# A change to a kernel

A Trainium2 kernel in raw Bass. Each change is traced through the code before it is run; then its result is given, and at the end why.

## The inputs

From the reference program:

~~~python
D_MODEL = 1024
BATCH = 1
SEQ = 512
DEPTH = 2
CHUNK = 64
N_A = DEPTH - DEPTH // 2
N_B = DEPTH // 2
EPS = 1e-6
DN_HEADS = 8
DN_HEAD_DIM = 128
DN_W = DN_HEADS * DN_HEAD_DIM
DN_CONV = 4
SW_Q_HEADS = 16
SW_KV_HEADS = 2
SW_HEAD_DIM = 64
SW_W = SW_Q_HEADS * SW_HEAD_DIM
SW_KV_W = SW_KV_HEADS * SW_HEAD_DIM
WINDOW = 128
WINDOW_CHUNKS = WINDOW // CHUNK
MEM_LEN = 256
MEM_HEADS = 4
MEM_HEAD_DIM = 128
MEM_W = MEM_HEADS * MEM_HEAD_DIM
D_FF = -(-8 * D_MODEL // (3 * 256)) * 256
A_IN = 4 * DN_W + 2 * DN_HEADS + MEM_W
A_OUT = DN_W + MEM_W
B_IN = SW_W + MEM_W
B_OUT = SW_W + MEM_W
kernel_name = 'yoco_gated_deltanet_swa_sink_alibi_memory'
_drawn_inputs = setup_inputs
def setup_inputs(seed: int = 0) -> dict:
    key = jax.random.key(seed)
    ks = iter(jax.random.split(key, 32))
    f32 = jnp.float32
    def nrm(shape, scale):
        return jax.random.normal(next(ks), shape, f32) * scale
    def gain(shape):
        return 1.0 + 0.02 * jax.random.normal(next(ks), shape, f32)
    x = nrm((BATCH, SEQ, D_MODEL), 1.0)
    mem = nrm((BATCH, MEM_LEN, D_MODEL), 1.0)
    a_norm = gain((N_A, D_MODEL))
    a_w_in = nrm((N_A, D_MODEL, A_IN), D_MODEL ** -0.5)
    a_conv = nrm((N_A, DN_CONV, 3 * DN_W), DN_CONV ** -0.5)
    a_A_log = jnp.log(jax.random.uniform(next(ks), (N_A, DN_HEADS), f32, 1.0, 16.0))
    dt = jnp.exp(jax.random.uniform(next(ks), (N_A, DN_HEADS), f32,
                                    math.log(1e-3), math.log(1e-1)))
    a_dt_bias = dt + jnp.log(-jnp.expm1(-dt))
    a_out_norm = gain((N_A, DN_HEAD_DIM))
    a_w_out = nrm((N_A, A_OUT, D_MODEL), A_OUT ** -0.5)
    kv_norm = gain((D_MODEL,))
    w_kv = nrm((D_MODEL, 2 * SW_KV_W), D_MODEL ** -0.5)
    k_norm = gain((SW_HEAD_DIM,))
    b_norm = gain((N_B, D_MODEL))
    b_w_in = nrm((N_B, D_MODEL, B_IN), D_MODEL ** -0.5)
    b_q_norm = gain((N_B, SW_HEAD_DIM))
    b_sinks = nrm((N_B, SW_Q_HEADS), 0.5)
    b_w_out = nrm((N_B, B_OUT, D_MODEL), B_OUT ** -0.5)
    mem_norm = gain((DEPTH, D_MODEL))
    w_mem_kv = nrm((DEPTH, D_MODEL, 2 * MEM_W), D_MODEL ** -0.5)
    mem_q_norm = gain((DEPTH, MEM_HEAD_DIM))
    mem_k_norm = gain((DEPTH, MEM_HEAD_DIM))
    ffn_norm = gain((DEPTH, D_MODEL))
    w_gate_up = nrm((DEPTH, D_MODEL, 2 * D_FF), D_MODEL ** -0.5)
    w_down = nrm((DEPTH, D_FF, D_MODEL), D_FF ** -0.5)
    return dict(x=x, mem=mem, a_norm=a_norm, a_w_in=a_w_in, a_conv=a_conv, a_A_log=a_A_log,
                a_dt_bias=a_dt_bias, a_out_norm=a_out_norm, a_w_out=a_w_out, kv_norm=kv_norm,
                w_kv=w_kv, k_norm=k_norm, b_norm=b_norm, b_w_in=b_w_in, b_q_norm=b_q_norm,
                b_sinks=b_sinks, b_w_out=b_w_out, mem_norm=mem_norm, w_mem_kv=w_mem_kv,
                mem_q_norm=mem_q_norm, mem_k_norm=mem_k_norm, ffn_norm=ffn_norm,
                w_gate_up=w_gate_up, w_down=w_down)
def setup_inputs(seed=0):
    import zlib
    import numpy as np
    out = dict(_drawn_inputs(seed))
    spreads = {}
    factors = {'a_norm': 3.127,
     'a_out_norm': 5.144,
     'kv_norm': 8.0,
     'k_norm': 8.0,
     'b_norm': 8.0,
     'b_q_norm': 8.0,
     'b_sinks': 8.0,
     'mem_norm': 8.0,
     'mem_q_norm': 8.0,
     'mem_k_norm': 8.0,
     'ffn_norm': 2.828}
    for name, (base, spread) in spreads.items():
        noise = np.random.default_rng([zlib.crc32(name.encode()), seed]).standard_normal(out[name].shape)
        drawn = base * np.exp(spread * noise) if base else spread * noise
        out[name] = __import__('jax').numpy.asarray(drawn.astype(out[name].dtype))
    for name, factor in factors.items():
        out[name] = (out[name] * factor).astype(out[name].dtype)
    return out
~~~

## The kernel

This version passes the check below. Parts that the changes do not touch are left out, as marked.

~~~python
import math
from contextlib import ExitStack
import numpy as np
import concourse.bass as bass
from concourse import mybir
F32 = mybir.dt.float32
F32R = mybir.dt.float32r
ALU = mybir.AluOpType
ACT = mybir.ActivationFunctionType
AX = mybir.AxisListType
P = 128
D_MODEL = 1024
SEQ = 512
MEM_LEN = 256
DN_HEADS = 8
DN_W = DN_HEADS * P
MEM_HEADS = 4
MEM_W = MEM_HEADS * P
SW_HEADS = 16
# ... lines 20 to 23 left out
KT = D_MODEL // P
NT = SEQ // P
MT_ = MEM_LEN // P
CAT = (DN_W + MEM_W) // P
# ... lines 28 to 30 left out
QPB = P // SW_DIM
# ... lines 32 to 35 left out
BLOCK0, TILE0 = {}, {}
_b = _n = 0
for _name, _count in _order:
    BLOCK0[_name], TILE0[_name] = _b, _n
# ... lines 40 to 43 left out
OUT_SUB = (CAT // 2, CAT // 2)
# ... lines 45 to 62 left out
(IDENT, ONES, ONES64, TRIU, NEG_LOWER, LEVEL0) = range(6)
# ... lines 64 to 85 left out
(CQ, CK, CV, SZ, QN, KN, TT, ZZ, AT, MM, PM, DD, EG, VB, KBG, KDEC, E0, E1, EC) = range(19)
WS = 19
def yoco_kernel(nc, x, mem, w_stream, w_out, w_down, w_ba, cols_in, squares_in, dist_in, out):
    with ExitStack() as ctx:
# ... lines 90 to 94 left out
        act_hi = sb("act_hi", [P, KT + CAT, SEQ], F32R)
        act_lo = sb("act_lo", [P, KT + CAT, SEQ], F32R)
# ... lines 97 to 100 left out
        kmem = sb("kmem", [P, 2 * MEM_HEADS, MEM_LEN])
# ... lines 102 to 107 left out
        bank = ctx.enter_context(nc.psum_tensor("bank", [P, 8, 512], F32))
        class S:
# ... lines 110 to 118 left out
            block_used = sem("block_used")
# ... lines 120 to 148 left out
            ba_dve = sem("ba_dve")
# ... lines 150 to 154 left out
            c_ready = sem("c_ready")
            sz_done = sem("sz_done")
# ... lines 157 to 159 left out
            rr_done = sem("rr_done")
            qn_done = sem("qn_done")
            kn_done = sem("kn_done")
# ... lines 163 to 167 left out
            gb_done = sem("gb_done")
            eg_done = sem("eg_done")
            dm_pre = sem("dm_pre")
            dm_done = sem("dm_done")
            kb_done = sem("kb_done")
            vtr_done = sem("vtr_done")
# ... lines 174 to 178 left out
            gg_done = sem("gg_done")
            at_done = sem("at_done")
            mt_done = sem("mt_done")
            z_pre = sem("z_pre")
            z_done = sem("z_done")
            t_tr = sem("t_tr")
            t_done = sem("t_done")
# ... lines 186 to 194 left out
            s_done = sem("s_done")
            o_done = sem("o_done")
            osq = sem("osq")
            oss = sem("oss")
            o_ln = sem("o_ln")
            o_rstd = sem("o_rstd")
            o_t1 = sem("o_t1")
            o_t2 = sem("o_t2")
            o_hi = sem("o_hi")
            o_lo = sem("o_lo")
# ... lines 205 to 208 left out
            mq_n = sem("mq_n")
# ... lines 210 to 218 left out
            mq_lo = sem("mq_lo")
# ... lines 220 to 263 left out
        def due(n):
            return not isinstance(n, int) or n > 0
        def at_once(eng):
            eng.wait_ge(S.consts_loaded, 16)
# ... lines 268 to 276 left out
        def w(i):
            return ws[:, i, :]
        def w4(i):
            return ws[:, i, :].rearrange("p (t c) -> p t c", t=NT)
        def sq(i):
            return sq_c[:, i, :]
        def over_tiles(i):
            return sq_c[:, i:i + 1, :].to_broadcast([P, NT, P])
        def col(name, i=0):
            return cols[:, COLS[name] + i:COLS[name] + i + 1]
        def psum(b, n=512):
            return bank[:, b, 0:n]
        def psum4(b):
            return bank[:, b, :].rearrange("p (t c) -> p t c", t=NT)
        def tt(i, t):
            return ws[:, i, t * P:(t + 1) * P]
        result = ws[:, 0:8, :].rearrange("p (t a) c -> p t (a c)", t=NT)
        STORES = ((0, KT // 2), (KT // 2, KT - 1), (KT - 1, KT))
        D = [2, 3, 4, 5, 6, 7]
# ... lines 296 to 299 left out
        BETA, GG, GCUM, GL, EDEC, NBEG, TMP1, TMP2 = range(8)
        def dn(i):
            return dn_s[:, i, :].rearrange("p (h t) -> p h t", h=DN_HEADS)
        def dn_bcast(i, h):
            return dn(i)[:, h, :].unsqueeze(2).to_broadcast([P, NT, P])
# ... lines 305 to 335 left out
        def _(sp):
# ... lines 337 to 379 left out
            for first, end in STORES:
                sp.wait_ge(S.fin_done, end)
                sp.dma_start(out.rearrange("(t p) d -> p t d", p=P)[:, :, first * P:end * P],
                             result[:, :, first * P:end * P]).then_inc(stored, 16)
            sp.wait_ge(stored, 16 * len(STORES))
        @block.gpsimd
        def _(pool):
            def lower(it, c, width):
                pool.wait_ge(S.hi_done, 4 * it + c + 1)
# ... lines 389 to 395 left out
                for j in range(count // 4 * 4, count):
                    lower(0, b0 + j, subtiles(b0 + j))
# ... lines 398 to 404 stand in the diff
                    o_lower(h - 1)
                pool.wait_ge(S.eg_done, h + 1)
                pool.wait_ge(S.qn_done, h + 1)
                nc.gpsimd.tensor_tensor(w(EG), w(EG), w(QN), ALU.mult).then_inc(S.qd_done, 1)
                if following:
                    for j in range(4):
                        lower(h + 1, BLOCK0["dn"] + j + 2, KT)
# ... lines 412 to 416 left out
            turns(pool, DN_HEADS - 1, lambda h: delta(h, True))
            delta(DN_HEADS - 1, False)
            o_lower(DN_HEADS - 1)
            for j in range(2, MEM_HEADS):
                lower(0, BLOCK0["mq0"] + j, KT)
            for name, count in _order[4:]:
# ... lines 423 to 429 stand in the diff
                for k in ks:
                    wsl = slice(k * P, (k + 1) * P)
                    for m, (wt, at) in enumerate(((w_hi, act_hi), (w_hi, act_lo), (w_lo, act_hi))):
# ... lines 433 to 440 stand in the diff
            def transposes4(dst, source):
                for t in range(NT):
                    mm = nc.tensor.transpose(bank[:, dst, t * P:(t + 1) * P], tt(source, t), sq(IDENT))
                return mm
# ... lines 445 to 510 left out
            def key_sums_dn(h):
                pe.wait_ge(S.sq_done, 2 * h + 1)
                nc.tensor.matmul(psum(D[1]), sq(ONES), w(PM), start=True, stop=True).then_inc(S.ss_done, 1)
            def delta(h, fill):
                if h == 0:
                    key_sums_dn(0)
                pe.wait_ge(S.sq_done, 2 * h + 2)
# ... lines 518 to 523 stand in the diff
                if due(h):
                    pe.wait_ge(S.o_ln, h)
                    pe.wait_ge(S.v_done, NT * h)
# ... lines 527 to 537 stand in the diff
                transposes4(D[5], KN).then_inc(S.ktr_done, 1)
                pe.wait_ge(S.kb_done, h + 1)
# ... lines 540 to 559 stand in the diff
                            mm = nc.tensor.matmul(bank[:, D[3 - g], i * P:(i + 1) * P], tt(MM, t), tt(TT, t),
                                                  start=True, stop=True)
                        mm.then_inc(S.p_mm, 1)
                    fill(10 + 2 * k, 11 + 2 * k)
                    for g in range(2):
# ... lines 565 to 568 left out
                        for i, t in enumerate(half_tiles(g)):
                            if k < LEVELS - 1:
                                nc.tensor.matmul(bank[:, D[4 + g], i * P:(i + 1) * P], tt(ZZ, t), tt(PM, t),
                                                 start=True, stop=True)
                            mm = nc.tensor.matmul(bank[:, D[4 + g], (2 + i) * P:(3 + i) * P], tt(PM, t), tt(ZZ, t),
                                                  start=True, stop=True)
                        mm.then_inc(S.tz_mm, 1)
                    fill(11 + 2 * k, 12 + 2 * k)
                pe.wait_ge(S.tz_done, 12 * h + 12)
                pe.wait_ge(S.kbg_done, h + 1)
# ... lines 579 to 585 stand in the diff
                        pe.wait_ge(S.v_done, n)
# ... lines 587 to 593 stand in the diff
                    mm.then_inc(S.v_mm, 1)
                    o_acc = bank[:, D[5], t * P:(t + 1) * P]
# ... lines 596 to 611 stand in the diff
            pe.wait_ge(S.ba_copied, 1)
            for t in range(NT):
                mm = nc.tensor.transpose(bank[:, D[0], t * 16:(t + 1) * 16], ws[0:16, E1, t * P:(t + 1) * P],
                                         sq_c[0:16, IDENT, 0:16])
# ... lines 616 to 630 left out
            def next_heads(h):
                def fill(first, end):
                    for j in range(first // KT, (end - 1) // KT + 1):
                        proj_dn(h + 1, j, range(max(first - KT * j, 0), min(end - KT * j, KT)))
                return fill
            each_head(lambda h: delta(h, next_heads(h)))
            def mem_project(layer, j, ks):
                name = f"mq{layer}"
                if ks[0] == 0:
                    acc_ready(TILE0[name] + j)
                product(0, BLOCK0[name] + j, KT, 0, lambda k: H_AT[layer] + k, psum(j % 2), True, True, ks=ks)
# ... lines 642 to 656 stand in the diff
                    pe.wait_ge(S.mq_sq, u + 1)
                    if due(u):
                        pe.wait_ge(S.mq_ln, u)
                    nc.tensor.matmul(psum(D[0]), sq(ONES), w(2), start=True, stop=True).then_inc(S.mq_ss, 1)
                def scores(j):
                    u = layer * MEM_HEADS + j
                    pe.wait_ge(S.mq_n, u + 1)
                    if due(u):
# ... lines 665 to 671 stand in the diff
                scores(0)
                for j in range(MEM_HEADS):
# ... lines 674 to 678 left out
                    else:
                        if j + 2 == MEM_HEADS:
                            if layer == 0:
                                pe.wait_ge(S.o_lo, DN_HEADS)
# ... lines 683 to 688 left out
                    for m in range(MT_):
                        for t in range(NT):
                            p_t = ws[:, 4:6, :].rearrange("p a c -> p (a c)")[
                                :, t * MEM_LEN + m * P:t * MEM_LEN + (m + 1) * P]
                            mm = nc.tensor.transpose(bank[:, D[4] + m, t * P:(t + 1) * P], p_t, sq(IDENT))
# ... lines 694 to 699 stand in the diff
                    for m in range(MT_):
                        mm = nc.tensor.matmul(psum(D[1]), vmem[:, u, m * P:(m + 1) * P], w(6 + m),
                                              start=(m == 0), stop=(m == MT_ - 1))
# ... lines 703 to 716 stand in the diff
                    if hidden and first:
                        product(i, c + 1, sub[1], sub[0], act_of, psum(j), False, True, ks=range(sub[1] - 1))
                        pe.wait_ge(S.f_lo, hidden)
                        product(i, c + 1, sub[1], sub[0], act_of, psum(j), False, True, ks=range(sub[1] - 1, sub[1]))
                        return
                    product(i, c + 1, sub[1], sub[0], act_of, psum(j), False, True)
# ... lines 723 to 734 left out
            def turn_result(k):
                pe.wait_ge(S.acc_free, TILE0[LAST] + k + 1)
# ... lines 737 to 846 left out
            for u in range(SW_HEADS // QPB):
                following = u + 1 < SW_HEADS // QPB
# ... lines 849 to 863 left out
        def _(act):
            def a(out_, in_, func, **kw):
                return nc.scalar.activation(out_, in_, func, **kw)
            def upper(it, c):
                b = 4 * it + c
                if isinstance(b, int) and b >= N_BLOCKS:
                    return
                width = subtiles(b if isinstance(b, int) else c + 4) * P
                s = c % RING
                act.wait_ge(raw_loaded[s], 16 * it + 16 * (c // RING) + 16)
                if due(b - RING + 1):
                    act.wait_ge(S.block_used, b - RING + 1)
                a(w_hi[:, s, 0:width], w_raw[:, s, 0:width], ACT.Copy).then_inc(S.hi_done, 1)
# ... lines 877 to 909 left out
            def mem_keys(layer):
                for j in range(MEM_HEADS):
# ... lines 912 to 919 left out
                    act.wait_ge(S.acc_free, TILE0[f"mem{layer}"] + 2 * j + 2)
# ... lines 921 to 932 left out
            a(st[:, 8:12], st[:, 2:6], ACT.Ln, scale=1.0 / D_MODEL, bias=col("eps")).then_inc(S.x_ln, 1)
            act.wait_ge(S.x_ln, 1)
            a(st[:, 8:12], st[:, 8:12], ACT.Exp, scale=-0.5).then_inc(S.x_rstd, 1)
            act.wait_ge(S.x_rstd, 1)
            act.wait_ge(S.x_raw_tr, KT)
            for t in range(NT):
                a(rows(0, t), rows(0, t), ACT.Copy, scale=st[:, 8 + t:9 + t]).then_inc(S.x_scaled, 1)
            act.wait_ge(S.ba_loaded, 16)
            a(ba_w[:, 0, :], w(E0)[:, 0:KT * 16], ACT.Copy).then_inc(S.ba_hi, 1)
            mem_keys(1)
            for k in range(KT):
                act.wait_ge(S.x_tr, k + 1)
                a(act_hi[:, k, :], psum(D[k % 4]), ACT.Copy, scale=col("a_norm", k)).then_inc(S.x_evac_hi, 1)
            def conv_tile(h, j):
                c = BLOCK0["dn"] + j
                upper(h, c + 2)
                if j < 3:
                    at_once(act)
                    act.wait_ge(S.block_used, 4 * h + c + 1)
                    nc.scalar.activation(w(CQ + j), psum(j % 2), ACT.Copy,
                                         scale=conv_w(h, j, 3)).then_inc(S.cv_tap, 1)
            act.wait_ge(S.ba_mm, 1)
            ba_ps = bank[:, D[0], 0:NT * 16].rearrange("p (t c) -> p c t", t=NT)
            a(dn(TMP1), ba_ps[:, 0:DN_HEADS, :], ACT.Exp, scale=-1.0).then_inc(S.ba_act, 1)
            a(st[:, 16:24], cols[:, COLS["a_log"]:COLS["a_log"] + DN_HEADS], ACT.Exp).then_inc(S.ba_act, 1)
            act.wait_ge(S.ba_dve, 2)
            a(dn(GL), dn(GL), ACT.Exp, scale=-1.0).then_inc(S.ba_act, 1)
            act.wait_ge(S.ba_act, 3)
            a(dn(GL), dn(GL), ACT.Ln, bias=sq_c[:, ONES, 0:1]).then_inc(S.ba_act, 1)
            conv_tile(0, 0)
            act.wait_ge(S.ba_dve, 7)
            a(dn_s[:, GL, :], bank[:, D[2], 0:32], ACT.Exp).then_inc(S.ba_act, 1)
            a(dn(EDEC), dn(TMP1), ACT.Exp).then_inc(S.ba_act, 1)
            a(dn(TMP2), dn(GCUM), ACT.Exp).then_inc(S.ba_act, 1)
            def silu_qk(h):
                act.wait_ge(S.acc_free, TILE0["dn"] + 4 * h + 2)
                a(ws[:, CQ:CK + 1, :], ws[:, CQ:CK + 1, :], ACT.Silu).then_inc(S.c_ready, 1)
            def silu_v(h):
                act.wait_ge(S.acc_free, TILE0["dn"] + 4 * h + 3)
                a(w(CV), w(CV), ACT.Silu).then_inc(S.c_ready, 1)
            def square_k(h):
                act.wait_ge(S.c_ready, 2 * h + 1)
                if due(h):
                    act.wait_ge(S.tz_mm, 12 * h)
                a(w(PM), w(CK), ACT.Square).then_inc(S.sq_done, 1)
            def square_q(h):
                if due(h):
                    act.wait_ge(S.o_done, h)
                a(w(E0), w(CQ), ACT.Square).then_inc(S.sq_done, 1)
            def rr_k(h):
# ... lines 983 to 1019 stand in the diff
                    square_q(h + 1)
                    rr_k(h + 1)
                act.wait_ge(S.oss, h + 1)
                a(w(E1), psum(D[2]), ACT.Ln, scale=1.0 / P, bias=col("eps")).then_inc(S.o_ln, 1)
                act.wait_ge(S.o_ln, h + 1)
                a(w(E1), w(E1), ACT.Exp, scale=-0.5).then_inc(S.o_rstd, 1)
            conv_tile(0, 1)
            a(act_hi[:, 16:18, :].rearrange("p a (b c) -> p (a b) c", c=P),
              cols[:, COLS["pick"]:COLS["pick"] + DN_HEADS].unsqueeze(2).to_broadcast([P, DN_HEADS, P]),
              ACT.Copy).then_inc(S.pick_done, 1)
            conv_tile(0, 2)
            act.wait_ge(S.rw_mm, 1)
            a(act_hi[:, 18, :], psum(D[3]), ACT.Copy).then_inc(S.rw_hi, 1)
# ... lines 1033 to 1040 left out
            def mem_square(layer, j):
                act.wait_ge(S.acc_free, TILE0[f"mq{layer}"] + j + 1)
                if due(layer * MEM_HEADS + j):
                    act.wait_ge(S.mq_n, layer * MEM_HEADS + j)
# ... lines 1045 to 1052 left out
            def mem_attention(layer):
# ... lines 1054 to 1056 left out
                def rstd_q(j):
                    u = layer * MEM_HEADS + j
                    act.wait_ge(S.mq_ss, u + 1)
                    a(w(2), psum(D[0]), ACT.Ln, scale=1.0 / P, bias=col("eps")).then_inc(S.mq_ln, 1)
                    act.wait_ge(S.mq_ln, u + 1)
                    a(w(2), w(2), ACT.Exp, scale=-0.5, bias=col("ln_q")).then_inc(S.mq_rstd, 1)
# ... lines 1063 to 1066 left out
                for j in range(MEM_HEADS):
# ... lines 1068 to 1073 left out
                    if due(u):
                        act.wait_ge(S.mq_p, u)
                    for t in range(NT):
# ... lines 1077 to 1082 stand in the diff
                    a(w(6), psum(D[4]), ACT.Copy).then_inc(S.mq_pt, 1)
                    if j + 2 < MEM_HEADS:
                        square(j + 2)
                    act.wait_ge(S.mq_o, u + 1)
                    a(act_hi[:, cat_tile(layer, KT + j), :], psum(D[1]), ACT.Copy).then_inc(S.mq_hi, 1)
            mem_attention(0)
            def residual(name, gain, r, last):
# ... lines 1090 to 1097 stand in the diff
                            continue
                        act.wait_ge(S.acc_free, TILE0[name] + k + 1)
                        q = KT * r + k
# ... lines 1101 to 1103 left out
                        at_once(act)
                        nc.scalar.activation(act_hi[:, H_NEXT[name] + k, :], xT[:, k, :], ACT.Copy,
                                             scale=gain(k)).then_inc(S.r_hi, 1)
# ... lines 1107 to 1112 left out
            def result_out(k):
                act.wait_ge(S.fin_tr, k + 1)
                a(result[:, :, k * P:(k + 1) * P], psum4(D[k % 4]), ACT.Copy).then_inc(S.fin_done, 1)
            def rstd(r):
                act.wait_ge(S.r_ss, r + 1)
                a(w(R_T), psum(D[0]), ACT.Ln, scale=1.0 / D_MODEL, bias=col("eps")).then_inc(S.r_ln, 1)
                act.wait_ge(S.r_ln, r + 1)
                a(w(R_T), w(R_T), ACT.Exp, scale=-0.5).then_inc(S.r_done, 1)
            def ffn(layer):
                for half in range(2):
                    c = BLOCK0[f"up{layer}{half}"]
                    def pair(it, j):
# ... lines 1125 to 1127 left out
                        act.wait_ge(S.acc_free, 4 * it + TILE0[f"up{layer}{half}"] + 2 * j + 1)
# ... lines 1129 to 1183 left out
            for u in range(SW_HEADS // QPB):
                following = u + 1 < SW_HEADS // QPB
                if following:
                    sw_rstd_q(u + 1)
                for e in range(QPB):
                    n = 2 * u + e
                    act.wait_ge(S.sw_nm, n + 1)
                    for t in range(NT):
                        a(swp(e)[:, t, SW_DIM:], swp(e)[:, t, SW_DIM:], ACT.Exp,
                          bias=st[:, 36 + 4 * e + t:37 + 4 * e + t], accum_out=st[:, 44 + 4 * e + t:45 + 4 * e + t]).then_inc(S.sw_exp, 1)
                    a(st[:, 52 + 4 * e:56 + 4 * e], st[:, 36 + 4 * e:40 + 4 * e], ACT.Exp,
                      bias=col("sinks", n)).then_inc(S.sw_exp, 1)
# ... lines 1196 to 1212 left out
        def _(dve):
            V = nc.vector
            def mul(out_, x_, y_):
                return V.tensor_tensor(out_, x_, y_, ALU.mult)
            def sub(out_, x_, y_):
                return V.tensor_tensor(out_, x_, y_, ALU.subtract)
            def stt(out_, x_, scalar, y_, op0, op1):
                return V.scalar_tensor_tensor(out=out_, in0=x_, scalar=scalar, in1=y_, op0=op0, op1=op1)
# ... lines 1221 to 1266 left out
            def conv_tile(h, j):
# ... lines 1268 to 1270 left out
                else:
                    dve.wait_ge(S.block_used, 4 * h + BLOCK0["dn"] + 4)
                    if due(h):
                        dve.wait_ge(S.sz_done, h)
                    cp(w(EC), psum(1)).then_inc(S.acc_free, 1)
            def conv_tap(h, j, d):
# ... lines 1277 to 1280 left out
                stt(w(CQ + j)[:, d:], psum(j % 2)[:, 0:SEQ - d], conv_w(h, j, 3 - d), w(CQ + j)[:, d:],
                    ALU.mult, ALU.add).then_inc(S.cv_conv if d < 3 else S.acc_free, 1)
# ... lines 1283 to 1286 left out
            cp(ws[0:16, E1, :], bank[0:16, D[3], :]).then_inc(S.ba_copied, 1)
            dve.wait_ge(S.ba_act, 1)
            V.tensor_tensor(dn(TMP2), ba_ps[:, DN_HEADS:, :], over_t("dt"), ALU.add).then_inc(S.ba_dve, 1)
            dve.wait_ge(S.ba_dve, 1)
            stt(dn(GL), dn(TMP2), -1.0, dn(TMP2), ALU.mult, ALU.max).then_inc(S.ba_dve, 1)
            V.tensor_scalar(dn(TMP1), dn(TMP1), 1.0, None, ALU.add).then_inc(S.ba_dve, 1)
            dve.wait_ge(S.ba_dve, 3)
            V.reciprocal(dn(BETA), dn(TMP1)).then_inc(S.ba_dve, 1)
            dve.wait_ge(S.ba_act, 4)
            stt(dn(TMP2), dn(TMP2), 0.0, dn(GL), ALU.max, ALU.add).then_inc(S.ba_dve, 1)
            dve.wait_ge(S.ba_dve, 5)
            stt(dn(GG), dn(TMP2), -1.0, st[:, 16:24].unsqueeze(2).to_broadcast([P, DN_HEADS, NT]),
                ALU.mult, ALU.mult).then_inc(S.ba_g, 1)
            V.memset(w(KBG), 0.0).then_inc(S.rw_cols, 1)
            dve.wait_ge(S.rw_cols, 1)
            dve.wait_ge(S.ba_g, 1)
            for half, source in enumerate((GG, BETA)):
                for part in range(2):
                    cp(row_cols(half)[:, :, 32 * part:32 * part + DN_HEADS],
                       dn(source).rearrange("p h t -> p t h")).then_inc(S.rw_cols, 1)
            conv_tile(0, 0)
            dve.wait_ge(S.ba_cum, 1)
            cp(dn_s[:, GCUM, :], bank[:, D[1], 0:32]).then_inc(S.ba_dve, 1)
            dve.wait_ge(S.ba_dve, 6)
# ... lines 1311 to 1347 stand in the diff
                        dve.wait_ge(S.p_mm, n + g + 1)
                        own = slice(SEQ // 2 * g, SEQ // 2 * (g + 1))
                        mul(w(PM)[:, own].rearrange("p (t c) -> p t c", c=P),
                            bank[:, D[3 - g], 0:SEQ // 2].rearrange("p (t c) -> p t c", c=P),
                            sq_c[:, LEVEL0 + k:LEVEL0 + k + 1, :].to_broadcast([P, NT // 2, P])).then_inc(S.p_done, 1)
                    for g in range(2):
                        dve.wait_ge(S.tz_mm, n + g + 1)
                        own = slice(SEQ // 2 * g, SEQ // 2 * (g + 1))
                        if k < LEVELS - 1:
                            both = ws[:, TT:ZZ + 1, own]
                            sub(both, both, bank[:, D[4 + g], :].rearrange("p (a c) -> p a c", a=2)
# ... lines 1359 to 1366 stand in the diff
                    dve.wait_ge(S.v_mm, NT * h + t + 1)
                    cp(tt(E0, t), bank[:, D[3], 0:P]).then_inc(S.v_done, 1)
                    if t == NT - 1:
                        break
                    fill(2, t + 1)
                    dve.wait_ge(S.s_mm, 3 * h + t + 1)
                    if t == 0:
                        cp(state[:], bank[:, D[4], 0:P]).then_inc(S.s_done, 1)
                    else:
                        dve.wait_ge(S.s_done, 3 * h + t)
# ... lines 1377 to 1389 stand in the diff
            for half in range(2):
                part = slice(P // 2 * half + 32, P // 2 * (half + 1))
                sub(act_hi[part, 18, :], bank[part, D[3], :], act_hi[part, 18, :].bitcast(F32)).then_inc(S.rw_done, 1)
            conv_tile(0, 3)
            normed_k(0)
            turns(dve, DN_HEADS - 1, lambda h: delta(h, lambda j, d=None: conv_tap(h + 1, j, d) if d else
                                                     conv_tile(h + 1, j)))
            def mem_raw(layer, j):
                dve.wait_ge(S.block_used, BLOCK0[f"mq{layer}"] + j + 1)
                if due(layer * MEM_HEADS + j - 1):
                    dve.wait_ge(S.mq_n, layer * MEM_HEADS + j - 1)
                if layer == 0:
                    cp(w(j % 2), psum(j % 2)).then_inc(S.acc_free, 1)
                else:
                    mul(w(j % 2), psum(j % 2), w(R_T)).then_inc(S.acc_free, 1)
            def mem_attention(layer):
                def normed(j):
                    u = layer * MEM_HEADS + j
                    dve.wait_ge(S.mq_rstd, u + 1)
                    if u == 0:
                        dve.wait_ge(S.o_t2, DN_HEADS)
# ... lines 1411 to 1417 stand in the diff
                    u = layer * MEM_HEADS + j
                    dve.wait_ge(S.mq_sc, u + 1)
                    if due(2 * u):
                        dve.wait_ge(S.mq_max, 2 * u)
                    V.tensor_reduce(st[:, 24:28], bank[:, D[2]:D[2] + 2, :].rearrange("p a (b c) -> p (a b) c", b=2),
                                    AX.X, ALU.max).then_inc(S.mq_max, 1)
                    dve.wait_ge(S.mq_max, 2 * u + 1)
                    V.tensor_scalar(st[:, 28:32], st[:, 24:28], -1.0, None, ALU.mult).then_inc(S.mq_max, 1)
# ... lines 1426 to 1428 left out
                    V.reciprocal(st[:, 32:36], st[:, 32:36]).then_inc(S.mq_rcp, 1)
                    dve.wait_ge(S.mq_rcp, u + 1)
                    p4 = ws[:, 4:6, :].rearrange("p a (b c) -> p (a b) c", b=2)
                    mul(p4, p4, st[:, 32:36].unsqueeze(2).to_broadcast([P, NT, MEM_LEN])).then_inc(S.mq_p, 1)
# ... lines 1433 to 1436 left out
                    if j + 2 < MEM_HEADS:
                        mem_raw(layer, j + 2)
# ... lines 1439 to 1445 stand in the diff
                    for j in range(2):
                        k = 2 * i + j
                        dve.wait_ge(S.block_used, 4 * i + BLOCK0[name] + 2 * j + 2)
                        V.tensor_tensor(xT[:, k, :], xT[:, k, :], psum(j), ALU.add
# ... lines 1450 to 1460 left out
                        else:
                            V.tensor_tensor(w(SQ_T), w(SQ_T), w(13 + j), ALU.add).then_inc(S.r_acc, 1)
                        dve.wait_ge(S.r_hi, q + 1)
                        stt(act_lo[:, H_NEXT[name] + k, :], xT[:, k, :], gain(k), hi(H_NEXT[name] + k),
                            ALU.mult, ALU.subtract).then_inc(S.r_lo, 1)
                turns(dve, KT // 2, body)
            def ffn(layer):
                for half in range(2):
                    c = BLOCK0[f"up{layer}{half}"]
                    def pair(it, j):
                        f = HALF * (2 * layer + half) + 2 * it + j
                        dve.wait_ge(S.block_used, 4 * it + c + 2 * j + 1)
# ... lines 1473 to 1475 left out
                        mul(w(j % 2), psum(0), w(R_T)).then_inc(S.acc_free, 1)
                        dve.wait_ge(S.block_used, 4 * it + c + 2 * j + 2)
                        mul(w(4 + j % 2), psum(1), w(R_T)).then_inc(S.acc_free, 1)
                        dve.wait_ge(S.f_silu, f + 1)
                        dve.wait_ge(S.acc_free, 4 * it + TILE0[f"up{layer}{half}"] + 2 * j + 2)
# ... lines 1481 to 1484 left out
                        tile_ = hid_tile(layer, it, j)
# ... lines 1486 to 1627 left out
~~~

## The check

Each version is built for the chip and then run in the instruction-level simulator with its race detector on. The run must end, and the outputs must be finite and agree with the reference within bounds. A version can fail by a data race, a semaphore race, a deadlock, NaN or inf, wrong values, a read of memory that it has not written, or a refusal by the build. The simulator fills memory that was never written with NaN and refuses most reads of bytes that still belong to an earlier tile. The race detector takes semaphore waits and drains, with what follows from them, as order. Queue order serves between TensorE's matmuls and transposes, except in the row-tile case below; on another engine it does not order a compute instruction's write after an earlier compute instruction's read, whatever the distance. It also counts as data races, when nothing orders them, two engines on one PSUM bank and 32-partition quadrant, reads included; two matmuls from different row tiles of one tiling mode into one bank and quadrant; and two Pool instructions in which different Q7 cores both read or both write the same 16 partitions, the cores being counted from each operand's start partition. A wait on an engine's compute instruction covers its earlier compute instructions. Most reads of SBUF or PSUM bytes last written under another tensor's name are refused, padding included.

## Change 1, to the kernel above

~~~diff
--- before.py
+++ after.py
@@ -398,7 +398,7 @@
             def o_lower(h):
                 at_once(pool)
                 pool.wait_ge(S.o_hi, h + 1)
-                nc.gpsimd.tensor_tensor(act_lo[:, h + KT, :], w(MM), act_hi[:, h + KT, :].bitcast(F32),
+                nc.gpsimd.tensor_tensor(act_lo[:, h + KT, :], w(SZ), act_hi[:, h + KT, :].bitcast(F32),
                                         ALU.subtract).then_inc(S.o_lo, 1)
             def delta(h, following):
                 if due(h):
@@ -423,7 +423,7 @@
                 lower_all(name, count)
         @block.tensor
         def _(pe):
-            def product(it, c, nsub, k0, act0, acc, start, stop, n=SEQ, off=0, ks=None):
+            def product(it, c, nsub, k0, act0, acc, start, stop, n=SEQ, off=0, ks=None, used=1):
                 ks = range(nsub) if ks is None else ks
                 if ks[0] == 0:
                     pe.wait_ge(S.lo_done, 4 * it + c + 1)
@@ -433,8 +433,8 @@
                         mm = nc.tensor.matmul(acc, wt[:, c % RING, wsl], at[:, act0(k0 + k), off:off + n],
                                               start=(start and k == 0 and m == 0),
                                               stop=(stop and k == nsub - 1 and m == 2))
-                if ks[-1] == nsub - 1:
-                    mm.then_inc(S.block_used, 1)
+                if ks[-1] == nsub - 1 and used:
+                    mm.then_inc(S.block_used, used)
             def acc_ready(n):
                 if due(n - 1):
                     pe.wait_ge(S.acc_free, n - 1)
@@ -518,6 +518,10 @@
                 if due(h):
                     pe.wait_ge(S.at_done, h)
                 nc.tensor.matmul(psum(D[0]), sq(ONES), w(E0), start=True, stop=True).then_inc(S.ss_done, 1)
+                pe.wait_ge(S.c_ready, 2 * h + 2)
+                if due(3 * h):
+                    pe.wait_ge(S.s_done, 3 * h)
+                transposes4(D[4], CV).then_inc(S.vtr_done, 1)
                 if h == 0:
                     pe.wait_ge(S.rw_done, 2)
                     pe.wait_ge(S.pick_done, 1)
@@ -527,11 +531,7 @@
                 for half in range(2):
                     nc.tensor.matmul(psum(D[2 + half]), pick(h, half), rows(half), start=True, stop=True
                                      ).then_inc(S.gb_done, 1)
-                pe.wait_ge(S.c_ready, 2 * h + 2)
-                if due(3 * h):
-                    pe.wait_ge(S.s_done, 3 * h)
-                transposes4(D[4], CV).then_inc(S.vtr_done, 1)
-                fill(0, 4)
+                fill(0, 2)
                 pe.wait_ge(S.kn_done, h + 1)
                 if due(h):
                     pe.wait_ge(S.o_t1, h)
@@ -540,20 +540,20 @@
                 for t in range(NT):
                     mm = nc.tensor.matmul(bank[:, D[1], t * P:(t + 1) * P], tt(KN, t), tt(PM, t), start=True, stop=True)
                 mm.then_inc(S.gg_done, 1)
+                fill(2, 9)
+                pe.wait_ge(S.z_done, h + 1)
+                pe.wait_ge(S.dm_pre, h + 1)
+                transposes4(D[2], ZZ).then_inc(S.t_tr, 1)
                 pe.wait_ge(S.qn_done, h + 1)
                 for t in range(NT):
                     mm = nc.tensor.matmul(bank[:, D[0], t * P:(t + 1) * P], tt(KN, t), tt(QN, t), start=True, stop=True)
                 mm.then_inc(S.gg_done, 1)
-                fill(4, 10)
-                pe.wait_ge(S.z_done, h + 1)
-                pe.wait_ge(S.dm_pre, 2 * h + 1)
-                transposes4(D[2], ZZ).then_inc(S.t_tr, 1)
-                fill(10, 12)
+                fill(9, 12)
                 for k in range(1, LEVELS):
                     n = 12 * h + 2 * (k - 1)
                     for g in range(2):
                         if k == 1:
-                            pe.wait_ge(S.t_done, h + 1)
+                            pe.wait_ge(S.t_done, 2 * h + 2)
                         else:
                             pe.wait_ge(S.tz_done, n + g - 1)
                         for i, t in enumerate(half_tiles(g)):
@@ -579,7 +579,6 @@
                 for t in range(NT):
                     mm = nc.tensor.matmul(bank[:, D[2], t * P:(t + 1) * P], tt(KBG, t), tt(ZZ, t), start=True, stop=True)
                 mm.then_inc(S.nw_mm, 1)
-                pe.wait_ge(S.at_done, h + 1)
                 for t in range(NT):
                     n = NT * h + t
                     if due(n):
@@ -587,7 +586,10 @@
                     v_acc = bank[:, D[3], 0:P]
                     mm = nc.tensor.matmul(v_acc, tt(ZZ, t), tt(VB, t), start=True, stop=(t == 0))
                     if t:
-                        fill(23 + 2 * t, 24 + 2 * t)
+                        if t < NT - 1:
+                            fill(23 + 2 * t, 24 + 2 * t)
+                        elif h + 1 < DN_HEADS:
+                            key_sums_dn(h + 1)
                         pe.wait_ge(S.nw_done, h + 1)
                         pe.wait_ge(S.s_done, 3 * h + t)
                         mm = nc.tensor.matmul(v_acc, tt(MM, t), state[:], start=False, stop=True)
@@ -596,16 +598,15 @@
                     pe.wait_ge(S.qd_done, h + 1)
                     if t:
                         nc.tensor.matmul(o_acc, state[:], tt(EG, t), start=True, stop=False)
-                    fill(24 + 2 * t, 25 + 2 * t)
+                    fill(min(24 + 2 * t, 29), min(25 + 2 * t, 30))
                     pe.wait_ge(S.v_done, n + 1)
                     if t < NT - 1:
                         nc.tensor.matmul(bank[:, D[4], 0:P], tt(KDEC, t), ws[:, E0, t * P:(t + 1) * P],
                                          start=True, stop=True).then_inc(S.s_mm, 1)
+                    pe.wait_ge(S.at_done, h + 1)
                     mm = nc.tensor.matmul(o_acc, ws[:, E0, t * P:(t + 1) * P], tt(AT, t), start=(t == 0), stop=True)
                 mm.then_inc(S.o_done, 1)
-                fill(31, 32)
-                if h + 1 < DN_HEADS:
-                    key_sums_dn(h + 1)
+                fill(30, 32)
                 pe.wait_ge(S.osq, h + 1)
                 nc.tensor.matmul(psum(D[2]), sq(ONES), w(E1), start=True, stop=True).then_inc(S.oss, 1)
             proj_dn(0, 0)
@@ -642,15 +643,20 @@
             def out_ahead(layer, j):
                 name = f"out{layer}"
                 act_of = (lambda k: cat_tile(layer, k))
-                if j == 0:
-                    acc_ready(TILE0[name])
-                    product(0, BLOCK0[name], OUT_SUB[0], 0, act_of, psum(0), True, False)
+                def first_part(tile_):
+                    acc_ready(TILE0[name] + tile_)
+                    product(0, BLOCK0[name] + 2 * tile_, OUT_SUB[0], 0, act_of, psum(tile_), True, False,
+                            used=1 - tile_)
+                    product(0, BLOCK0[name] + 2 * tile_ + 1, OUT_SUB[1], OUT_SUB[0], act_of, psum(tile_), False, True,
+                            ks=range(0, KT - OUT_SUB[0]))
+                def second_part(tile_):
+                    pe.wait_ge(S.mq_lo, MEM_HEADS * layer + MEM_HEADS - 1)
+                    product(0, BLOCK0[name] + 2 * tile_ + 1, OUT_SUB[1], OUT_SUB[0], act_of, psum(tile_), False, True,
+                            ks=range(KT - OUT_SUB[0], OUT_SUB[1] - 1))
+                if j < 2:
+                    first_part(j)
                 else:
-                    product(0, BLOCK0[name] + 1, OUT_SUB[1], OUT_SUB[0], act_of, psum(0), False, True,
-                            ks=range(0, KT - OUT_SUB[0]))
-                    pe.wait_ge(S.mq_lo, MEM_HEADS * layer + MEM_HEADS - 1)
-                    product(0, BLOCK0[name] + 1, OUT_SUB[1], OUT_SUB[0], act_of, psum(0), False, True,
-                            ks=range(KT - OUT_SUB[0], OUT_SUB[1] - 1))
+                    second_part(j - 2)
             def mem_attention(layer):
                 def sums(j):
                     u = layer * MEM_HEADS + j
@@ -665,7 +671,7 @@
                         pe.wait_ge(S.mq_p, u)
                     for t in range(NT):
                         mm = nc.tensor.matmul(bank[:, D[2] + t // 2, (t % 2) * MEM_LEN:(t % 2 + 1) * MEM_LEN],
-                                              tt(3, t), kmem[:, u, :], start=True, stop=True)
+                                              tt(EG, t), kmem[:, u, :], start=True, stop=True)
                     mm.then_inc(S.mq_sc, 1)
                 sums(0)
                 mem_project(layer, 1, range(KT // 2 if layer else 0, KT))
@@ -694,6 +700,8 @@
                     mm.then_inc(S.mq_tr, 1)
                     if j + 2 < MEM_HEADS:
                         mem_project(layer, j + 2, range(7, KT))
+                    elif j + 1 == MEM_HEADS:
+                        out_ahead(layer, 2)
                     pe.wait_ge(S.mq_pt, 2 * u + 2)
                     if due(u):
                         pe.wait_ge(S.mq_lo, u)
@@ -703,14 +711,17 @@
                     mm.then_inc(S.mq_o, 1)
                     if j + 1 < MEM_HEADS:
                         scores(j + 1)
+                    else:
+                        out_ahead(layer, 3)
             delta(DN_HEADS - 1, lambda first, end: mem_project(0, 0, range(first, min(end, KT))) if first < KT else None)
             mem_attention(0)
             def out_tiles(name, layer, sub, act_of, ahead=False, hidden=None):
                 def tile(i, j):
                     c = BLOCK0[name] + 2 * j
                     first = isinstance(i, int) and (i, j) == (0, 0)
-                    if ahead and first:
-                        product(i, c + 1, sub[1], sub[0], act_of, psum(j), False, True, ks=range(sub[1] - 1, sub[1]))
+                    if ahead and isinstance(i, int) and i == 0:
+                        product(i, c + 1, sub[1], sub[0], act_of, psum(j), False, True, ks=range(sub[1] - 1, sub[1]),
+                                used=1 + j)
                         return
                     acc_ready(TILE0[name] + 2 * i + j)
                     product(i, c, sub[0], 0, act_of, psum(j), True, False)
@@ -983,37 +994,44 @@
                 act.wait_ge(S.ss_done, 2 * h + 1)
                 a(w(PM), psum(D[1]), ACT.Ln, bias=col("eps")).then_inc(S.rr_ln, 1)
                 act.wait_ge(S.rr_ln, 2 * h + 1)
-                a(w(PM), w(PM), ACT.Exp, scale=-0.5).then_inc(S.rr_done, 1)
+                a(psum(D[1]), w(PM), ACT.Exp, scale=-0.5).then_inc(S.rr_done, 1)
             def o_upper(h):
                 at_once(act)
                 act.wait_ge(S.o_t2, h + 1)
-                a(act_hi[:, h + KT, :], w(MM), ACT.Copy).then_inc(S.o_hi, 1)
+                a(act_hi[:, h + KT, :], w(SZ), ACT.Copy).then_inc(S.o_hi, 1)
             def delta(h, fill, following):
+                act.wait_ge(S.gb_done, 2 * h + 1)
+                a(w(EG), psum(D[2]), ACT.Exp).then_inc(S.eg_done, 1)
                 act.wait_ge(S.ss_done, 2 * h + 2)
                 a(w(E0), psum(D[0]), ACT.Ln, bias=col("eps")).then_inc(S.rr_ln, 1)
+                at_once(act)
+                act.wait_ge(S.dm_pre, h + 1)
+                for t in range(NT):
+                    nc.scalar.activation(tt(DD, t), tt(DD, t), ACT.Exp, bias=dn(TMP1)[:, h, t:t + 1]
+                                         ).then_inc(S.dm_done, 1)
                 act.wait_ge(S.rr_ln, 2 * h + 2)
-                a(w(E0), w(E0), ACT.Exp, scale=-0.5, bias=col("ln_q")).then_inc(S.rr_done, 1)
-                act.wait_ge(S.gb_done, 2 * h + 1)
-                a(w(EG), psum(D[2]), ACT.Exp).then_inc(S.eg_done, 1)
-                if due(h):
-                    o_upper(h - 1)
-                act.wait_ge(S.dm_pre, 2 * h + 2)
-                a(w(DD), w(DD), ACT.Exp).then_inc(S.dm_done, 1)
+                a(psum(D[0]), w(E0), ACT.Exp, scale=-0.5, bias=col("ln_q")).then_inc(S.rr_done, 1)
+                act.wait_ge(S.mt_done, h + 1)
+                a(w(MM), psum(D[1]), ACT.Copy).then_inc(S.t_done, 1)
                 fill(0)
                 act.wait_ge(S.t_tr, h + 1)
                 a(w(TT), psum(D[2]), ACT.Copy).then_inc(S.t_done, 1)
+                if due(h):
+                    o_upper(h - 1)
                 fill(1)
-                if following:
-                    silu_qk(h + 1)
                 act.wait_ge(S.acc_free, TILE0["dn"] + 4 * h + 4)
+                if due(h):
+                    act.wait_ge(S.o_lo, h)
                 a(w(SZ), w(EC), ACT.Silu).then_inc(S.sz_done, 1)
                 fill(2)
                 if following:
+                    silu_qk(h + 1)
+                if following:
+                    square_k(h + 1)
+                fill(3)
+                if following:
                     silu_v(h + 1)
                 act.preload_act_table_set("natural_log_exp_and_others")
-                fill(3)
-                if following:
-                    square_k(h + 1)
                 act.wait_ge(S.o_done, h + 1)
                 a(w(E1), psum(D[5]), ACT.Square).then_inc(S.osq, 1)
                 if following:
@@ -1077,6 +1095,11 @@
                         a(mq_p_of(t), bank[:, D[2] + t // 2, (t % 2) * MEM_LEN:(t % 2 + 1) * MEM_LEN], ACT.Exp, bias=st[:, 28 + t:29 + t], accum_out=st[:, 32 + t:33 + t]).then_inc(S.mq_exp, 1)
                     if j + 2 < MEM_HEADS:
                         upper(0, c + j + 4)
+                    elif j + 1 < MEM_HEADS:
+                        upper(0, c + j + 4)
+                        upper(0, c + j + 5)
+                    else:
+                        upper(0, c + j + 5)
                     act.wait_ge(S.mq_tr, u + 1)
                     if due(u):
                         act.wait_ge(S.mq_o, u)
@@ -1090,8 +1113,12 @@
                 def body(i):
                     for j in range(2):
                         k = 2 * i + j
-                        upper(i, BLOCK0[name] + 2 * j + 2)
-                        upper(i, BLOCK0[name] + 2 * j + 3)
+                        if name.startswith("out") and isinstance(i, int) and i == 0:
+                            if j == 1:
+                                upper(i, BLOCK0[name] + 5)
+                        else:
+                            upper(i, BLOCK0[name] + 2 * j + 2)
+                            upper(i, BLOCK0[name] + 2 * j + 3)
                         if name == LAST and k > 0:
                             result_out(k - 1)
                         if last:
@@ -1311,37 +1338,38 @@
             sub(dn_s[:, TMP1, :], bank[:, D[2], 0:32], dn_s[:, GCUM, :]).then_inc(S.ba_dve, 1)
             dve.wait_ge(S.ba_act, 7)
             stt(dn(NBEG), dn(BETA), -1.0, dn(TMP2), ALU.mult, ALU.mult).then_inc(S.ba_dve, 1)
-            dve.wait_ge(S.ba_dve, 8)
+            V.tensor_scalar(dn(TMP1), dn(GCUM), -1.0, None, ALU.mult).then_inc(S.ba_dve, 1)
+            dve.wait_ge(S.ba_dve, 9)
             def normed_k(h):
                 dve.wait_ge(S.rr_done, 2 * h + 1)
-                mul(w(KN), w(CK), w(PM)).then_inc(S.kn_done, 1)
+                mul(w(KN), w(CK), psum(D[1])).then_inc(S.kn_done, 1)
+            def o_finish(h):
+                dve.wait_ge(S.o_rstd, h + 1)
+                dve.wait_ge(S.o_t1, h + 1)
+                mul(w(SZ), w(SZ), w(E1)).then_inc(S.o_t2, 1)
             def delta(h, fill, following=True):
-                dve.wait_ge(S.rr_done, 2 * h + 2)
-                mul(w(QN), w(CQ), w(E0)).then_inc(S.qn_done, 1)
                 dve.wait_ge(S.gb_done, 2 * h + 2)
                 dve.wait_ge(S.kn_done, h + 1)
                 mul(w(PM), w(KN), psum(D[3])).then_inc(S.kb_done, 1)
                 dve.wait_ge(S.eg_done, h + 1)
                 V.tensor_tensor(w4(DD), psum4(D[2]), over_tiles(NEG_LOWER), ALU.add).then_inc(S.dm_pre, 1)
-                dve.wait_ge(S.dm_pre, 2 * h + 1)
-                sub(w4(DD), w4(DD), dn_bcast(GCUM, h)).then_inc(S.dm_pre, 1)
+                if due(h):
+                    o_finish(h - 1)
                 dve.wait_ge(S.vtr_done, h + 1)
                 mul(w4(VB), psum4(D[4]), dn_bcast(BETA, h)).then_inc(S.vb_done, 1)
-                dve.wait_ge(S.dm_done, h + 1)
+                dve.wait_ge(S.dm_done, NT * h + NT)
                 dve.wait_ge(S.gg_done, 2 * h + 1)
-                if due(h):
-                    dve.wait_ge(S.o_lo, h)
-                mul(w(MM), psum(D[1]), w(DD)).then_inc(S.mt_done, 1)
+                mul(psum(D[1]), psum(D[1]), w(DD)).then_inc(S.mt_done, 1)
                 dve.wait_ge(S.mt_done, h + 1)
-                mul(w4(ZZ), w4(MM), over_tiles(LEVEL0)).then_inc(S.z_pre, 1)
+                mul(psum4(D[3]), psum4(D[1]), over_tiles(LEVEL0)).then_inc(S.z_pre, 1)
                 dve.wait_ge(S.z_pre, h + 1)
-                sub(w4(ZZ), over_tiles(IDENT), w4(ZZ)).then_inc(S.z_done, 1)
-                dve.wait_ge(S.gg_done, 2 * h + 2)
-                mul(w(AT), psum(D[0]), w(DD)).then_inc(S.at_done, 1)
+                sub(w4(ZZ), over_tiles(IDENT), psum4(D[3])).then_inc(S.z_done, 1)
+                dve.wait_ge(S.rr_done, 2 * h + 2)
+                mul(w(QN), w(CQ), psum(D[0])).then_inc(S.qn_done, 1)
                 dve.wait_ge(S.ktr_done, h + 1)
                 mul(w4(KBG), psum4(D[5]), dn_bcast(NBEG, h)).then_inc(S.kbg_done, 1)
                 mul(w4(KDEC), psum4(D[5]), dn_bcast(EDEC, h)).then_inc(S.kdec_done, 1)
-                fill(0)
+                fill(0, 1)
                 for k in range(1, LEVELS):
                     n = 12 * h + 2 * (k - 1)
                     for g in range(2):
@@ -1359,8 +1387,12 @@
                                 ).then_inc(S.tz_done, 1)
                         else:
                             sub(w(ZZ)[:, own], w(ZZ)[:, own], bank[:, D[4 + g], SEQ // 2:]).then_inc(S.tz_done, 1)
-                    if k >= 4:
-                        fill(1, k - 3)
+                    if k <= 2:
+                        fill(0, k + 1)
+                    elif k <= 5:
+                        fill(1, k - 2)
+                dve.wait_ge(S.gg_done, 2 * h + 2)
+                mul(w(AT), psum(D[0]), w(DD)).then_inc(S.at_done, 1)
                 dve.wait_ge(S.nw_mm, h + 1)
                 cp(w(MM), psum(D[2])).then_inc(S.nw_done, 1)
                 for t in range(NT):
@@ -1377,13 +1409,11 @@
                         stt(state[:], state[:], dn(GL)[:, h, t:t + 1], bank[:, D[4], 0:P], ALU.mult, ALU.add
                             ).then_inc(S.s_done, 1)
                 fill(3)
+                dve.wait_ge(S.o_done, h + 1)
+                dve.wait_ge(S.sz_done, h + 1)
+                stt(w(SZ), psum(D[5]), col("out_norm"), w(SZ), ALU.mult, ALU.mult).then_inc(S.o_t1, 1)
                 if following:
                     normed_k(h + 1)
-                dve.wait_ge(S.o_rstd, h + 1)
-                mul(w(E1), psum(D[5]), w(E1)).then_inc(S.o_t1, 1)
-                dve.wait_ge(S.o_t1, h + 1)
-                dve.wait_ge(S.sz_done, h + 1)
-                stt(w(MM), w(E1), col("out_norm"), w(SZ), ALU.mult, ALU.mult).then_inc(S.o_t2, 1)
             conv_tile(0, 1)
             conv_tile(0, 2)
             dve.wait_ge(S.rw_hi, 1)
@@ -1411,7 +1441,7 @@
                     if due(u):
                         dve.wait_ge(S.mq_sc, u)
                     dve.wait_ge(S.acc_free, TILE0[f"mq{layer}"] + j + 1)
-                    stt(w(3), w(j % 2), col(f"mq{layer}"), w(2), ALU.mult, ALU.mult).then_inc(S.mq_n, 1)
+                    stt(w(EG), w(j % 2), col(f"mq{layer}"), w(2), ALU.mult, ALU.mult).then_inc(S.mq_n, 1)
                 normed(0)
                 mem_raw(layer, 1)
                 for j in range(MEM_HEADS):
@@ -1439,7 +1469,8 @@
                     dve.wait_ge(S.mq_hi, u + 1)
                     tile_ = cat_tile(layer, KT + j)
                     sub(act_lo[:, tile_, :], psum(D[1]), hi(tile_)).then_inc(S.mq_lo, 1)
-            delta(DN_HEADS - 1, lambda j, d=None: mem_raw(0, 0) if j == 0 else None, False)
+            delta(DN_HEADS - 1, lambda j, d=None: mem_raw(0, 0) if (j, d) == (0, 1) else None, False)
+            o_finish(DN_HEADS - 1)
             mem_attention(0)
             def residual(name, gain, r, last):
                 def body(i):
~~~

### Trace

1. The hunks in order, no judgement.
- Pool `o_lower`: reads `w(SZ)` in place of `w(MM)`.
- PE `product`: new `used` amount for `block_used`.
- PE `delta`: the CV transposes into D[4] move ahead of the gate matmuls; fills become (0,2), (2,9), (9,12); `dm_pre` threshold becomes h+1; the QK product into D[0] goes after `t_tr`; level 1 waits `t_done` 2h+2; the `at_done` wait moves down; `key_sums_dn(h+1)` moves into t=3.
- PE `out_ahead`, `scores`, `mem_attention`, `out_tiles`: two output tiles are started ahead; scores read `tt(EG, t)`.
- ACT: reciprocal roots go to psum D[1] and D[0]; `o_upper` reads SZ; DD is exponentiated per tile with bias TMP1; a new copy D[1] to MM counts `t_done`; silu, square and fill are reordered; `upper` calls move.
- DVE: TMP1 becomes -GCUM; `normed_k` and QN read PSUM; the decayed product stays in D[1], the level 0 mask goes to D[3]; QN goes after `z_done`; AT after the levels; output norm in SZ and `o_finish`.

2. `used`. In the output tiles, tile 0 gives 1 for its first block, tile 1's first block gives 0, tile 0's second block gives 1 and tile 1's second gives `used=1 + j` = 2. The total is 1+0+1+2 = 4 for four blocks, so later counts are kept. The early uses are delayed, not lost. Closed for the total.

3. PE fills, head h. The sequence is (0,2), (2,9), (9,12); then for k=1: (12,13), (13,14); for k=3: (16,17); for k=6: (22,23), (23,24). In the t loop come (24,25), (25,26), (26,27), (27,28), (28,29), then t=3 gives min(30,29)=29 to min(31,30)=30, and last (30,32). All 32 steps appear once. Tile 2 begins at step 16, needing tile 0's accumulator, which DVE frees in `fill(0, k + 1)` at k=2. Tile 3 begins at 24 and needs tile 1's, freed by `fill(1, k - 2)` at k=5. No cycle here.

4. Can `key_sums_dn(h+1)` at t=3 block for ever? It needs `square_k(h+1)`, which needs `silu_qk(h+1)` (tile 1's taps, freed at k=5) and `tz_mm` 12(h+1), which PE has passed. ACT's `fill(2)` needs tile 2's block, complete at step 24. Nothing in that chain needs o_done. It writes D[1], whose last reader, the MM copy, is covered by `t_done` 2h+2. Closed.

5. Root to PSUM, key side. ACT runs `a(w(PM), psum(D[1]), ACT.Ln ...)`, waits `rr_ln`, then writes `psum(D[1])`. DVE waits `rr_done` 2h+1 and reads D[1]; PE writes D[1] only after `kn_done` h+1. One PSUM tensor input, fp32 output, legal. The query side closes the same way through `rr_done` 2h+2 and `qn_done` on D[0].

6. The gate bank D[2]. ACT reads it for EG, then counts `eg_done`; DVE waits `eg_done` before reading D[2] into DD. PE transposes ZZ into D[2] only after `dm_pre` h+1. Ordered. The DD bias: `TMP1` is rewritten after `ba_act` 7, which covers the EDEC read; DVE later waits `ba_dve` 9, and ACT reads after `dm_pre`. Closed.

7. The product bank D[1], bank 3, head 0. DVE runs `mul(psum(D[1]), psum(D[1]), w(DD)).then_inc(S.mt_done, 1)`, so `mt_done` = 1. Two engines then go on:
- ACT: `act.wait_ge(S.mt_done, h + 1)`, then `a(w(MM), psum(D[1]), ACT.Copy).then_inc(S.t_done, 1)`, a read of bank 3 on 128 partitions.
- DVE: `dve.wait_ge(S.mt_done, h + 1)`, then `mul(psum4(D[3]), psum4(D[1]), over_tiles(LEVEL0)).then_inc(S.z_pre, 1)`, also a read of bank 3 on 128 partitions.
Does anything order them? ACT's copy waits for neither `z_pre` nor `z_done`. The DVE multiply waits only for `mt_done`; DVE waits on `t_done` nowhere in the printed lines between. ACT's preceding work, `rr_done` 2h+2, is waited for by DVE only later, before QN, and comes before the copy anyway. Both start on the same semaphore value. They touch one bank in all four quadrants. The Trainium skill's PSUM page says ScalarE and VectorE reads of one bank and quadrant collide even read against read, with wrong data mostly returned. The check counts it. This is a finding, and it repeats on every head.

8. The mask bank D[3]. DVE writes `psum4(D[3])` after its own read of the gate rows there. That read is `kb_done`, and the product it follows needs `gg_done` 2h+1, before which PE waited `kb_done`. PE writes D[3] next at level 1, after `z_done`. Closed.

9. CQ. QN now reads `w(CQ)` after `z_done`. ACT's `fill(0)` comes after the MM copy, and `conv_tile` for the next head writes `w(CQ + j)` after `block_used` 4(h+1)+c+1. PE reaches that count at step 8, inside `fill(2, 9)`, before it waits `qn_done`. Formerly `dm_pre` 2h+2 came after QN on DVE and ordered it. Now only `mt_done` is waited, which precedes QN. The ACT lines that bind `fill` are left out; if fill(0) is `conv_tile(h+1, 0)`, as on DVE, the write of CQ is unordered against the QN read. A second, likely finding of the same class.

10. SZ and MM. ACT's silu of SZ waits `o_lo` h, so Pool's read of SZ is over, and that Pool read follows `o_hi`, after ACT's own read. `o_t1` waits `o_done` and `sz_done`; `o_finish` waits `o_rstd` and `o_t1`. The MM write by ACT follows the state matmuls of the previous head: PE issued them before `gg_done` 2h+1, for which DVE waited before `mt_done`. Closed.

11. AT and DD. AT is written late; PE waits `at_done` h+1 before it reads AT. The next write of DD follows `eg_done`, after a gate matmul that PE issues past `at_done`. Closed.

12. Weighing. No deadlock appears in the traced chains, and no printed new operand is illegal. The unordered ACT and DVE reads of bank 3 after `mt_done` are certain from the printed lines and are met in head 0. The CQ hazard follows shortly after. The forecast is a data race, first as a PSUM bank conflict.

Verdict before the run: it fails with a data race (chance of passing: 4 in 100).

### Result

The version failed with a data race.

~~~text
PsumBankConflict: PSUM bank conflict (core 0): Activation READ(bank) and the earlier DVE READ(bank) both use PSUM bank 3, partitions 0-31, and nothing orders them: the earlier instruction is DVE instruction #99 and engine Activation is only synchronized with DVE instructions through #98.
Prior Instruction I-11539 : DVE TensorTensor wait:S[mt_done]>=1 out=[dt.float32@bank_set+2560:[[4096, 128], [1, 512]]] in=[dt.float32@bank_set+1536:[[4096, 128], [1, 512]], dt.float32@sq_c_set+640:[[1536, 128], [0, 4], [1, 128]]] op=AluOpType.mult  update:S[z_pre]++1
Current Instruction I-9341 : ACT Activation wait:S[mt_done]>=1 out=[dt.float32@ws_set+4608:[[9728, 128], [1, 512]]] in=[dt.float32@bank_set+1536:[[4096, 128], [1, 512]], 0, 1, 0] func=ActivationFunctionType.Copy  update:S[t_done]++1
~~~

## Trying a fix

Step 7 found this fault: #99 is the `z_pre` multiply reading bank 3, and the `t_done` copy waits only `mt_done` 1. The copy must wait `z_pre`. Step 9's `CQ` hazard and the `psum(D[5])` reads after `o_done` are the same slip.

~~~diff
--- before.py
+++ after.py
@@ -1012,6 +1012,7 @@
                 act.wait_ge(S.rr_ln, 2 * h + 2)
                 a(psum(D[0]), w(E0), ACT.Exp, scale=-0.5, bias=col("ln_q")).then_inc(S.rr_done, 1)
-                act.wait_ge(S.mt_done, h + 1)
+                act.wait_ge(S.z_pre, h + 1)
                 a(w(MM), psum(D[1]), ACT.Copy).then_inc(S.t_done, 1)
+                act.wait_ge(S.qn_done, h + 1)
                 fill(0)
                 act.wait_ge(S.t_tr, h + 1)
@@ -1370,4 +1371,5 @@
                 mul(w4(KBG), psum4(D[5]), dn_bcast(NBEG, h)).then_inc(S.kbg_done, 1)
                 mul(w4(KDEC), psum4(D[5]), dn_bcast(EDEC, h)).then_inc(S.kdec_done, 1)
+                dve.wait_ge(S.qn_done, h + 1)
                 fill(0, 1)
                 for k in range(1, LEVELS):
@@ -1410,5 +1412,5 @@
                             ).then_inc(S.s_done, 1)
                 fill(3)
-                dve.wait_ge(S.o_done, h + 1)
+                dve.wait_ge(S.osq, h + 1)
                 dve.wait_ge(S.sz_done, h + 1)
                 stt(w(SZ), psum(D[5]), col("out_norm"), w(SZ), ALU.mult, ALU.mult).then_inc(S.o_t1, 1)
~~~

`z_pre` orders the bank 3 reads. `qn_done` protects `CQ` from ACT's likely tap and, in the last head, from DVE's `mem_raw`. `osq` follows `o_done` and ends ACT's bank 7 read before DVE's. No new wait closes a cycle: QN needs only earlier ACT and PE work, and the square needs nothing after `o_t1`. The rest is the left-out lines, and memory attention and output tiles that this run never reached. Chance of passing: 74 in 100.

The patched version passed the check.

The pass confirms that the four waits together satisfy the check; no hunk ran alone, and the patched version was not run on a chip. It cures the bank 3 fault. ACT's `qn_done` wait also holds back the `upper` copy in what is likely `fill(0)`, a guess at left-out lines; a wait inside `conv_tile` before the tap would not. DVE's is likely needed only in the last head, so `mem_raw` could hold it: in the others DVE's tap most likely waits for ACT's tap, in lines left out.

## Why change 1 failed

The rule comes from the check and the Trainium skill's PSUM page: two engines on one bank and quadrant conflict, reads included. A shared producer semaphore orders neither reader against the other.

Before the change the product went to `w(MM)` and the mask was applied to `w4(MM)`, so DVE alone read bank 3 there.

A chip would be harmed when the reads overlap: the page measured `PSUM_COLLISION` for ScalarE and VectorE reads of one bank and quadrant, mostly with wrong data. This kernel on a chip was not run.

The trace in hindsight. Step 7 decided it, with the right pair, bank and semaphore value.

Step 10 is false where it ends "Closed": it counts `o_t1`'s waits but not the bank. ACT's Square and DVE's output product both read `psum(D[5])` after `o_done` h+1, with no printed order between them. Before the change DVE's `o_rstd` wait came first and covered the Square. The patched version orders them with `osq`.

Step 9 rested on left-out lines binding `fill`; its CQ hazard is likely, and the patched version removes it with ACT's wait on `qn_done`. The trace missed the twin in the last head: DVE's `mem_raw(0, 0)` writes `w(0)`, which is CQ, after its own QN read. DVE's wait on `qn_done` orders that.

The failing run settles only step 7. No run showed the other hazards by themselves.

To carry over. When a change moves an intermediate from SBUF into PSUM or adds a reader of a bank, list every TensorE, ACT and DVE access to that bank. Each pair on different engines that shares a quadrant, reads included, must be ordered by waits, directly or through other engines.
